# Moving the last RMS-norm rsqrt chains of each boundary from Pool to the Vector engine, and reordering boundary work on the Scalar and Vector engines

A Trainium2 kernel in raw Bass, reviewed for correctness before it was run.

## The reference

~~~python
import math
import jax, jax.numpy as jnp
from jax import lax
import numpy as np
D_MODEL = 1024
BATCH = 1
SEQ = 512
DEPTH = 2
GRID_W = 64
CTX_LEN = 256
ROPE_THETA = 10000.0
EPS = 1e-6
NEG_INF = -1e30
Q_BLOCK = 128
D_FF = 4 * D_MODEL
MLA_HEADS = 8
MLA_NOPE = 64
MLA_ROPE = 32
MLA_V = 64
MLA_Q_RANK = 256
MLA_KV_RANK = 128
MLA_SCALE = (MLA_NOPE + MLA_ROPE) ** -0.5
DIFF_HEADS = 4
DIFF_HD = 64
DIFF_SCALE = DIFF_HD ** -0.5
GQA_HEADS = 8
GQA_KV_HEADS = 2
GQA_GROUP = GQA_HEADS // GQA_KV_HEADS
GQA_HD = 64
NA_HEADS = 8
NA_HD = 64
NA_WIN_ROWS = 8
NA_WIN_COLS = 16
NA_COL_CHUNK = 16
NA_COL_BAND = NA_COL_CHUNK + NA_WIN_COLS
HEAD_SCALE = GQA_HD ** -0.5
EVEN_SPLITS = (MLA_Q_RANK, MLA_KV_RANK, MLA_ROPE,
               DIFF_HEADS * 2 * DIFF_HD, DIFF_HEADS * 2 * DIFF_HD, DIFF_HEADS * 2 * DIFF_HD)
EVEN_IN = sum(EVEN_SPLITS)
EVEN_MIX = MLA_HEADS * MLA_V + DIFF_HEADS * 2 * DIFF_HD
ODD_SPLITS = (GQA_HEADS * GQA_HD, GQA_KV_HEADS * GQA_HD, GQA_KV_HEADS * GQA_HD,
              NA_HEADS * NA_HD, NA_HEADS * NA_HD, NA_HEADS * NA_HD)
ODD_IN = sum(ODD_SPLITS)
ODD_MIX = GQA_HEADS * GQA_HD + NA_HEADS * NA_HD
kernel_name = 'hybrid_flow_backbone'
def rms_norm(x, g):
    xf = x.astype(jnp.float32)
    y = xf * lax.rsqrt(jnp.mean(xf * xf, axis=-1, keepdims=True) + EPS)
    return (y * g.astype(jnp.float32)).astype(x.dtype)
def modulate(u, shift, scale):
    return u * (1 + scale) + shift
def split_cols(p, sizes):
    return jnp.split(p, np.cumsum(sizes)[:-1].tolist(), axis=-1)
def axial_angles(seq_len, rot_dim):
    t = jnp.arange(seq_len, dtype=jnp.int32)
    row = (t // GRID_W).astype(jnp.float32)
    col = (t % GRID_W).astype(jnp.float32)
    n = rot_dim // 4
    inv = ROPE_THETA ** (-jnp.arange(n, dtype=jnp.float32) / n)
    return jnp.concatenate([row[:, None] * inv, col[:, None] * inv], axis=-1)
def apply_rope(x, ang):
    half = x.shape[-1] // 2
    shape = (1, ang.shape[0]) + (1,) * (x.ndim - 3) + (half,)
    cos = jnp.cos(ang).reshape(shape).astype(x.dtype)
    sin = jnp.sin(ang).reshape(shape).astype(x.dtype)
    x1, x2 = x[..., :half], x[..., half:]
    return jnp.concatenate([x1 * cos - x2 * sin, x2 * cos + x1 * sin], axis=-1)
def sweep_query_blocks(fn, *qs):
    b, s = qs[0].shape[:2]
    nb = s // Q_BLOCK
    blocks = tuple(jnp.moveaxis(q.reshape((b, nb, Q_BLOCK) + q.shape[2:]), 1, 0) for q in qs)
    out = lax.map(lambda a: fn(*a), blocks)
    out = jnp.moveaxis(out, 0, 1)
    return out.reshape((b, s) + out.shape[3:])
def attend_mla(q_nope, q_rope, k_nope, k_rope, v):
    s = (jnp.einsum('bqhd,bkhd->bhqk', q_nope, k_nope)
         + jnp.einsum('bqhr,bkr->bhqk', q_rope, k_rope)).astype(jnp.float32) * MLA_SCALE
    p = jax.nn.softmax(s, axis=-1).astype(v.dtype)
    return jnp.einsum('bhqk,bkhd->bqhd', p, v)
def attend_diff(q, k, v, lam):
    s = jnp.einsum('bqhmd,bkhmd->bhmqk', q, k).astype(jnp.float32) * DIFF_SCALE
    p = jax.nn.softmax(s, axis=-1)
    p = p[:, :, 0] - lam * p[:, :, 1]
    return jnp.einsum('bhqk,bkhv->bqhv', p.astype(v.dtype), v)
def attend_gqa(q, k, v):
    s = jnp.einsum('bqhgd,bkhd->bhgqk', q, k).astype(jnp.float32) * HEAD_SCALE
    p = jax.nn.softmax(s, axis=-1).astype(v.dtype)
    return jnp.einsum('bhgqk,bkhd->bqhgd', p, v)
def neighbourhood_attention(q, k, v, k_ctx, v_ctx, rpb):
    b, s, h, d = q.shape
    rows = s // GRID_W
    win_r = min(NA_WIN_ROWS, rows)
    n_chunks = GRID_W // NA_COL_CHUNK
    q_col = np.arange(GRID_W).reshape(n_chunks, NA_COL_CHUNK)
    band_start = np.clip(q_col[:, 0] - NA_WIN_COLS // 2, 0, GRID_W - NA_COL_BAND)
    key_col = band_start[:, None] + np.arange(NA_COL_BAND)
    win_start = np.clip(q_col - NA_WIN_COLS // 2, 0, GRID_W - NA_WIN_COLS)
    col_mask = ((key_col[:, None, :] >= win_start[..., None])
                & (key_col[:, None, :] < win_start[..., None] + NA_WIN_COLS))
    rel_col_idx = np.clip(key_col[:, None, :] - q_col[..., None] + NA_WIN_COLS - 1,
                          0, 2 * NA_WIN_COLS - 2)
    kg = k.reshape(b, rows, GRID_W, h, d)
    vg = v.reshape(b, rows, GRID_W, h, d)
    qg = q.reshape(b, rows, n_chunks, NA_COL_CHUNK, h, d)
    n_ctx = k_ctx.shape[1]
    def row_block(args):
        r, q_row = args
        r0 = jnp.clip(r - win_r // 2, 0, rows - win_r)
        k_band = lax.dynamic_slice_in_dim(kg, r0, win_r, axis=1)
        v_band = lax.dynamic_slice_in_dim(vg, r0, win_r, axis=1)
        k_sub = k_band[:, :, key_col]
        v_sub = v_band[:, :, key_col]
        s_loc = jnp.einsum('bjqhd,bijkhd->bhjqik', q_row, k_sub).astype(jnp.float32) * HEAD_SCALE
        rel_row = r0 + jnp.arange(win_r) - r + NA_WIN_ROWS - 1
        bias = rpb[:, rel_row[None, None, :, None], rel_col_idx[:, :, None, :]]
        s_loc = jnp.where(col_mask[:, :, None, :], s_loc + bias[None].astype(jnp.float32), NEG_INF)
        s_loc = s_loc.reshape(b, h, n_chunks, NA_COL_CHUNK, win_r * NA_COL_BAND)
        s_ctx = jnp.einsum('bjqhd,bkhd->bhjqk', q_row, k_ctx).astype(jnp.float32) * HEAD_SCALE
        p = jax.nn.softmax(jnp.concatenate([s_ctx, s_loc], axis=-1), axis=-1).astype(v.dtype)
        p_ctx = p[..., :n_ctx]
        p_loc = p[..., n_ctx:].reshape(b, h, n_chunks, NA_COL_CHUNK, win_r, NA_COL_BAND)
        return (jnp.einsum('bhjqk,bkhd->bjqhd', p_ctx, v_ctx)
                + jnp.einsum('bhjqik,bijkhd->bjqhd', p_loc, v_sub))
    out = lax.map(row_block, (jnp.arange(rows), jnp.moveaxis(qg, 1, 0)))
    return jnp.moveaxis(out, 0, 1).reshape(b, s, h, d)
def even_mixer(a_lat, a_ctx, w_in, w_out, mla_q_norm, mla_w_uq, mla_kv_norm, mla_w_ukv,
               diff_lambda, diff_subln, lam_init, ang_mla, ang_head, want_ctx):
    lp = diff_lambda.astype(jnp.float32)
    lam = jnp.exp(jnp.sum(lp[0] * lp[1])) - jnp.exp(jnp.sum(lp[2] * lp[3])) + lam_init
    def project(a, rope):
        b, t, _ = a.shape
        cq, ckv, kr, dq, dk, dv = split_cols(a @ w_in, EVEN_SPLITS)
        q = (rms_norm(cq, mla_q_norm) @ mla_w_uq).reshape(b, t, MLA_HEADS, MLA_NOPE + MLA_ROPE)
        kv = (rms_norm(ckv, mla_kv_norm) @ mla_w_ukv).reshape(b, t, MLA_HEADS, MLA_NOPE + MLA_V)
        qn, qr = q[..., :MLA_NOPE], q[..., MLA_NOPE:]
        kn, v = kv[..., :MLA_NOPE], kv[..., MLA_NOPE:]
        dq = dq.reshape(b, t, DIFF_HEADS, 2, DIFF_HD)
        dk = dk.reshape(b, t, DIFF_HEADS, 2, DIFF_HD)
        dv = dv.reshape(b, t, DIFF_HEADS, 2 * DIFF_HD)
        if rope:
            qr, kr = apply_rope(qr, ang_mla), apply_rope(kr, ang_mla)
            dq, dk = apply_rope(dq, ang_head), apply_rope(dk, ang_head)
        return qn, qr, kn, kr, v, dq, dk, dv
    def merge(o_mla, o_diff):
        b, t = o_mla.shape[:2]
        o_diff = rms_norm(o_diff, diff_subln) * (1.0 - lam_init)
        return jnp.concatenate([o_mla.reshape(b, t, -1), o_diff.reshape(b, t, -1)], axis=-1) @ w_out
    qn_c, qr_c, kn_c, kr_c, v_c, dq_c, dk_c, dv_c = project(a_ctx, False)
    qn, qr, kn, kr, v, dq, dk, dv = project(a_lat, True)
    cat = lambda u, w: jnp.concatenate([u, w], axis=1)
    kn_all, kr_all, v_all = cat(kn_c, kn), cat(kr_c, kr), cat(v_c, v)
    dk_all, dv_all = cat(dk_c, dk), cat(dv_c, dv)
    o_lat = merge(sweep_query_blocks(lambda a, b: attend_mla(a, b, kn_all, kr_all, v_all), qn, qr),
                  sweep_query_blocks(lambda a: attend_diff(a, dk_all, dv_all, lam), dq))
    o_ctx = None
    if want_ctx:
        o_ctx = merge(attend_mla(qn_c, qr_c, kn_c, kr_c, v_c), attend_diff(dq_c, dk_c, dv_c, lam))
    return o_lat, o_ctx
def odd_mixer(a_lat, a_ctx, w_in, w_out, gqa_qk_norm, na_rpb, ang_head, want_ctx):
    def project(a, rope):
        b, t, _ = a.shape
        gq, gk, gv, nq, nk, nv = split_cols(a @ w_in, ODD_SPLITS)
        gq = rms_norm(gq.reshape(b, t, GQA_KV_HEADS, GQA_GROUP, GQA_HD), gqa_qk_norm[0])
        gk = rms_norm(gk.reshape(b, t, GQA_KV_HEADS, GQA_HD), gqa_qk_norm[1])
        gv = gv.reshape(b, t, GQA_KV_HEADS, GQA_HD)
        nq = nq.reshape(b, t, NA_HEADS, NA_HD)
        nk = nk.reshape(b, t, NA_HEADS, NA_HD)
        nv = nv.reshape(b, t, NA_HEADS, NA_HD)
        if rope:
            gq, gk = apply_rope(gq, ang_head), apply_rope(gk, ang_head)
        return gq, gk, gv, nq, nk, nv
    def merge(o_gqa, o_na):
        b, t = o_gqa.shape[:2]
        return jnp.concatenate([o_gqa.reshape(b, t, -1), o_na.reshape(b, t, -1)], axis=-1) @ w_out
    gq_c, gk_c, gv_c, nq_c, nk_c, nv_c = project(a_ctx, False)
    gq, gk, gv, nq, nk, nv = project(a_lat, True)
    gk_all = jnp.concatenate([gk_c, gk], axis=1)
    gv_all = jnp.concatenate([gv_c, gv], axis=1)
    o_lat = merge(sweep_query_blocks(lambda a: attend_gqa(a, gk_all, gv_all), gq),
                  neighbourhood_attention(nq, nk, nv, nk_c, nv_c, na_rpb))
    o_ctx = None
    if want_ctx:
        o_ctx = merge(attend_gqa(gq_c, gk_c, gv_c), attend_gqa(nq_c[:, :, :, None], nk_c, nv_c))
    return o_lat, o_ctx
def channel_mixer(a, w1, w2):
    return jnp.square(jax.nn.relu(a @ w1)) @ w2
def setup_inputs(seed: int = 0) -> dict:
    key = jax.random.key(seed)
    ks = jax.random.split(key, 22)
    n_even, n_odd = (DEPTH + 1) // 2, DEPTH // 2
    f32 = jnp.float32
    nrm = lambda k, shape: jax.random.normal(k, shape, f32)
    lin = lambda k, shape, fan_in: nrm(k, shape) * fan_in ** -0.5
    gain = lambda k, shape: 1.0 + 0.02 * nrm(k, shape)
    return {
        'x': nrm(ks[0], (BATCH, SEQ, D_MODEL)),
        'c': nrm(ks[1], (BATCH, D_MODEL)),
        'ctx': nrm(ks[2], (BATCH, CTX_LEN, D_MODEL)),
        'c_ctx': nrm(ks[3], (D_MODEL,)),
        'w_ada': lin(ks[4], (DEPTH, D_MODEL, 6 * D_MODEL), D_MODEL),
        'b_ada': 0.01 * nrm(ks[5], (DEPTH, 6 * D_MODEL)),
        'norm_g': gain(ks[6], (DEPTH, 4, D_MODEL)),
        'w_ff1': lin(ks[7], (DEPTH, D_MODEL, D_FF), D_MODEL),
        'w_ff2': lin(ks[8], (DEPTH, D_FF, D_MODEL), D_FF),
        'w_in_even': lin(ks[9], (n_even, D_MODEL, EVEN_IN), D_MODEL),
        'w_out_even': lin(ks[10], (n_even, EVEN_MIX, D_MODEL), EVEN_MIX),
        'mla_q_norm': gain(ks[11], (n_even, MLA_Q_RANK)),
        'mla_w_uq': lin(ks[12], (n_even, MLA_Q_RANK, MLA_HEADS * (MLA_NOPE + MLA_ROPE)), MLA_Q_RANK),
        'mla_kv_norm': gain(ks[13], (n_even, MLA_KV_RANK)),
        'mla_w_ukv': lin(ks[14], (n_even, MLA_KV_RANK, MLA_HEADS * (MLA_NOPE + MLA_V)), MLA_KV_RANK),
        'diff_lambda': 0.1 * nrm(ks[15], (n_even, 4, DIFF_HD)),
        'diff_subln': gain(ks[16], (n_even, 2 * DIFF_HD)),
        'w_in_odd': lin(ks[17], (n_odd, D_MODEL, ODD_IN), D_MODEL),
        'w_out_odd': lin(ks[18], (n_odd, ODD_MIX, D_MODEL), ODD_MIX),
        'gqa_qk_norm': gain(ks[19], (n_odd, 2, GQA_HD)),
        'na_rpb': 0.1 * nrm(ks[20], (n_odd, NA_HEADS, 2 * NA_WIN_ROWS - 1, 2 * NA_WIN_COLS - 1)),
    }
def reference(x, c, ctx, c_ctx, w_ada, b_ada, norm_g, w_ff1, w_ff2,
              w_in_even, w_out_even, mla_q_norm, mla_w_uq, mla_kv_norm, mla_w_ukv,
              diff_lambda, diff_subln, w_in_odd, w_out_odd, gqa_qk_norm, na_rpb):
    seq = x.shape[1]
    ang_mla = axial_angles(seq, MLA_ROPE)
    ang_head = axial_angles(seq, GQA_HD)
    silu_c, silu_cc = jax.nn.silu(c), jax.nn.silu(c_ctx)
    h, hc = x, ctx
    for layer in range(DEPTH):
        want_ctx = layer < DEPTH - 1
        mod = jnp.split((silu_c @ w_ada[layer] + b_ada[layer])[:, None, :], 6, axis=-1)
        mod_c = jnp.split(silu_cc @ w_ada[layer] + b_ada[layer], 6, axis=-1)
        g = norm_g[layer]
        a_lat = modulate(rms_norm(h, g[0]), mod[0], mod[1])
        a_ctx = modulate(rms_norm(hc, g[0]), mod_c[0], mod_c[1])
        i = layer // 2
        if layer % 2 == 0:
            lam_init = 0.8 - 0.6 * math.exp(-0.3 * layer)
            o_lat, o_ctx = even_mixer(a_lat, a_ctx, w_in_even[i], w_out_even[i], mla_q_norm[i], mla_w_uq[i],
                                      mla_kv_norm[i], mla_w_ukv[i], diff_lambda[i], diff_subln[i],
                                      lam_init, ang_mla, ang_head, want_ctx)
        else:
            o_lat, o_ctx = odd_mixer(a_lat, a_ctx, w_in_odd[i], w_out_odd[i], gqa_qk_norm[i], na_rpb[i],
                                     ang_head, want_ctx)
        h = h + mod[2] * rms_norm(o_lat, g[1])
        f = channel_mixer(modulate(rms_norm(h, g[2]), mod[3], mod[4]), w_ff1[layer], w_ff2[layer])
        h = h + mod[5] * rms_norm(f, g[3])
        if want_ctx:
            hc = hc + mod_c[2] * rms_norm(o_ctx, g[1])
            fc = channel_mixer(modulate(rms_norm(hc, g[2]), mod_c[3], mod_c[4]), w_ff1[layer], w_ff2[layer])
            hc = hc + mod_c[5] * rms_norm(fc, g[3])
    return h
_drawn_inputs = setup_inputs
def setup_inputs(seed=0):
    import zlib
    import numpy as np
    out = dict(_drawn_inputs(seed))
    spreads = {}
    factors = {'b_ada': 2.724,
     'mla_q_norm': 8.0,
     'mla_kv_norm': 8.0,
     'diff_subln': 18.868,
     'gqa_qk_norm': 8.0,
     'na_rpb': 8.0}
    for name, (base, spread) in spreads.items():
        noise = np.random.default_rng([zlib.crc32(name.encode()), seed]).standard_normal(out[name].shape)
        drawn = base * np.exp(spread * noise) if base else spread * noise
        out[name] = __import__('jax').numpy.asarray(drawn.astype(out[name].dtype))
    for name, factor in factors.items():
        out[name] = (out[name] * factor).astype(out[name].dtype)
    return out
~~~

## The kernel before

This version passed the check below.

Parts that the change does not touch are left out, as marked.

~~~python
from contextlib import ExitStack
import numpy as np
import concourse.bass as bass
from concourse import mybir
F32 = mybir.dt.float32
F32R = mybir.dt.float32r
BF16 = mybir.dt.bfloat16
I32 = mybir.dt.int32
ALU = mybir.AluOpType
ACT = mybir.ActivationFunctionType
AX = mybir.AxisListType
P = 128
D = 1024
KT = D // P
SEQ, CTX = 512, 256
TOK = SEQ + CTX
NT, NTL = TOK // P, SEQ // P
DFF = 4 * D
GRID_W, ROWS = 64, 8
EPS = 1e-6
UW = 256
UE = KT * UW
MLA_H, NOPE, ROPE, QH = 8, 64, 32, 96
MLA_SCALE = float(QH) ** -0.5
HEAD_SCALE = 0.125
LAM_INIT = 0.8 - 0.6
CHUNKS, CC, BAND = 4, 16, 32
BAND_START = [min(max(CC * j - 8, 0), GRID_W - BAND) for j in range(CHUNKS)]
EVEN_STARTS = [0, 256, 416, 672, 928, 1184, 1440, 1696]
ODD_STARTS = [UW * u for u in range(9)]
ODD_KINDS = ["gq", "gq", "gkv", "nq", "nq", "nk", "nk", "nv", "nv"]
FF_CHUNKS = DFF // (2 * UW)
C_G, C_B, C_C, C_QG, C_KG, C_SUB, C_END = 0, 64, 160, 176, 178, 179, 180
K_ID, K_ONE, K_END = 0, 128, 256
T_CH, T_SH, T_CM, T_SM, T_END = 0, 32, 96, 112, 144
# ... lines 36 to 54 left out
def build(nc, x, ctx, cols, rows, consts, tables, na_bias, w_ada, w_ff1, w_ff2, w_in_even,
          w_out_even, w_uq, w_ukv, w_in_odd, w_out_odd, out):
    steps = [attention_steps(0), attention_steps(1)]
    jobs = side_jobs()
    def win(w, c0):
        return w.rearrange("(k p) n -> p k n", p=P)[:, :, c0:c0 + UW]
    loads = [("s", win(w_ada[0], UW * a)) for a in range(8)]
# ... lines 62 to 72 left out
    with ExitStack() as stack:
        sem = lambda name: stack.enter_context(nc.semaphore(name))
# ... lines 75 to 81 left out
        KB = 1024
# ... lines 83 to 85 left out
        H = at[0]
        h = place("h", [P, NT, D], F32)
        dqz = place("dqz", [P, 8, TOK], F32, H)
        A = at[0]
        ahi = place("ahi", [P, KT, TOK], F32R)
        alo = place("alo", [P, KT, TOK], F32R)
        B = at[0]
        xn = place("xn", [P, NT, D], F32)
        C = at[0]
# ... lines 95 to 119 left out
        G = at[0]
# ... lines 121 to 168 left out
        ps = stack.enter_context(nc.psum_tensor("ps", [P, 8 * 512], F32))
# ... lines 170 to 221 left out
        def group(name):
            tg_index[name] = len(tg_list)
            tg_list.append(name)
        def norm_groups(tag, nt):
# ... lines 226 to 253 left out
        for half in range(2):
            group(("gate10", 0, half))
        norm_groups("pre11", NTL)
        for half in range(2):
            group(("gate11", 0, half))
# ... lines 259 to 267 left out
        def wait_groups_before(eng, n):
            for mine in (True, False):
                last = [i for i in range(n) if copied_by_scalar(i) == mine]
                if last:
# ... lines 272 to 281 left out
        G_QR = G_IN0 + 8 * NT
        G_V = G_QR + NT
# ... lines 284 to 287 left out
        G_END = G_OUT1 + 4 * NTL
        n_steps0 = len(steps[0])
        s_first_, count = {}, 0
        for layer in range(2):
# ... lines 292 to 294 left out
        S_TOTAL = count
# ... lines 296 to 304 left out
        for t in range(4):
            job_index["head", 0, t] = job_count
            job_count += 1
        for here in jobs:
            for j in here:
                job_index[j] = job_count
                job_count += 1
        sq_index = {}
        sq_list = ([("pre00", t) for t in range(NT)] + [("cq", t) for t in range(NT)]
                   + [("ckv", t) for t in range(NT)] + [("diffnorm", i) for i in range(24)])
        for post, pre, nt in (("post00", "pre01", NT), ("post01", "pre10", NT), ("post10", "pre11", NTL),
                              ("post11", None, NTL)):
            for t in range(nt):
                sq_list.append((post, t))
                if pre and t % 2 == 0 and t:
                    sq_list += [(pre, t - 2), (pre, t - 1)]
            if pre:
                sq_list += [(pre, nt - 2), (pre, nt - 1)]
        for i, name in enumerate(sq_list):
            sq_index[name] = i
        rstd_index = {}
        for post, pre, nt in ((None, "pre00", NT), ("post00", "pre01", NT), ("post01", "pre10", NT),
                              ("post10", "pre11", NTL), ("post11", None, NTL)):
            for b in range(nt // 2):
                for name in (post, pre):
                    if name:
                        rstd_index[name, b] = len(rstd_index)
        XN = {"pre00": 0, "pre01": 6, "pre10": 12, "pre11": 18}
        RES = {"00": 0, "01": 6, "10": 12, "11": 16}
        TS = {"pre00": 0, "out0": 16, "pre01": 32, "pre10": 48, "out1": 64, "pre11": 72, "end": 80}
        NSTREAM = {"pre00": 2, "out0": 2, "pre01": 2, "pre10": 2, "out1": 1, "pre11": 1}
        POST = {"in0": 0, "qr": 6, "diffnorm": 7, "in1": 9}
        dg_index = {}
        for tag, layer in (("gate00", 0), ("gate01", 0), ("gate10", 1), ("gate11", 1)):
            for s in streams[layer]:
                for half in range(2):
                    dg_index[tag, s, half] = len(dg_index)
        def norm_list(tag):
            return [(k, s) for s in range(NSTREAM[tag]) for k in range(KT)]
        def group_bank(name):
            n = tg_index[name]
            return n % 4 if name[0] == "pre01" and name[2] == 1 else 4 + n % 4
        def step_info(layer, i):
            kind, hd, t = steps[layer][i]
            tcol = slice(P * t, P * t + P)
            keys = [(0, SEQ), (SEQ, TOK)] if (layer == 1 or t < NTL) else [(SEQ, TOK)]
            ktiles = list(range(NT)) if (layer == 1 or t < NTL) else list(range(NTL, NT))
            if kind == "mla":
                sc = [(qslot[0:QH, hd % 2, tcol], [kslot[0:QH, hd % 2, a:b] for a, b in keys])]
                vals = [vmla[:, k, P * (hd // 2):P * (hd // 2) + P] for k in ktiles]
                return sc, vals, otok[:, t, 64 * hd:64 * hd + 64]
# ... lines 356 to 377 left out
        def _(sp):
# ... lines 379 to 394 left out
            def ff_load(layer, kind, chunk, half, r, unit_before):
                if unit_before is not None:
                    sp.wait_ge(s_lo, unit_before + 1)
                if kind == 1:
# ... lines 399 to 470 left out
        def _(pe):
# ... lines 472 to 485 left out
            def gate_rows(tag, layer):
                for s in streams[layer]:
                    for half in range(2):
# ... lines 489 to 491 left out
                        pe.matmul(bank(4 + n % 4), ones, diag[:, 2 * s + half, :, :].rearrange("p a b -> p (a b)"),
                                  start=True, stop=True).then_inc(s_tg, 1)
            def three_pass(dst, lhs, rhs, first, last):
                pe.matmul(dst, lhs[0], rhs[0], start=first, stop=False)
# ... lines 496 to 525 left out
            def attention(layer):
# ... lines 527 to 545 left out
                def probs_t(i):
                    T = T0[layer] + i
# ... lines 548 to 562 left out
                def values(i):
                    T = T0[layer] + i
# ... lines 565 to 598 left out
            def ff(layer, w0):
# ... lines 600 to 604 left out
                def first_hidden(w, m0):
                    pe.wait_ge(s_lo, w + 1)
                    for s in streams_:
                        if s == 1:
                            norm_transposes(f"pre{layer}1", 1)
                        for mt in range(2):
# ... lines 611 to 615 left out
                            if s == streams_[-1]:
                                last.then_inc(s_f1, 1)
                def hidden(c_par, wpos, wdyn, m0, mdyn, first=False):
                    for half in range(1 if first else 0, 2):
                        w = wpos + half
                        pe.wait_ge(s_lo, w + 1 + wdyn)
                        for mt in range(2):
# ... lines 623 to 633 left out
                            last.then_inc(s_f1, 1)
                def down(c_par, wpos, wdyn, mdone, mdyn, g0, gdyn, first=False):
                    pe.wait_ge(s_ulo, mdone + mdyn)
                    for half in range(2):
# ... lines 638 to 726 left out
            for t in range(NT):
                pe.wait_ge(s_gf, g - 3)
                value_cols = wukv[:, :].rearrange("p (h c) -> p h c", c=P)[:, :, NOPE:P]
                pe.matmul(bank(g % 4), ckvT[:, P * t:P * t + P], value_cols, start=True, stop=True).then_inc(s_g, 1)
                g += 1
            pe.wait_ge(s_post, POST["qr"] + 1)
# ... lines 733 to 740 left out
            def output_projection(layer, w0, g):
                nt = NT if layer == 0 else NTL
                tag = f"out{layer}"
                pe.wait_ge(s_oe, T0[layer] + len(steps[layer]))
                if layer == 0:
                    pe.wait_ge(s_jobf, job_count)
# ... lines 747 to 773 left out
            norm_transposes("pre11", 0)
            wait_groups_before(pe, tg_index["pre11", KT - 1, 0] + 1)
            pe.wait_ge(s_gf, G_END)
            ff(1, W_FF1)
# ... lines 778 to 823 left out
        def group_in(name, dst):
            size = int(np.prod(dst.shape[1:]))
            src = bank(group_bank(name), size, dst.shape[0])
            if len(dst.shape) > 2 and name[0] == "out1":
                src = src.rearrange("p (j r c) -> p j r c", j=CHUNKS, r=ROWS)
            elif len(dst.shape) > 2:
                src = src.rearrange("p (r j c) -> p r j c", j=CHUNKS, r=ROWS)
            return src
# ... lines 832 to 867 left out
        def _(act):
            ac = [0]
            def split_hi(w, dyn=0, dyn_end=0, dyn_raw=0):
# ... lines 871 to 873 left out
                else:
                    act.wait_ge(s_raw[r % 2], 16 * (r // 2 - 2) + dyn_raw)
                if unit_before(w) is not None:
                    end, value = unit_end(unit_before(w))
                    act.wait_ge(end, value + dyn_end)
                act.activation(whi[wslot(w)][:, :, :], raw_slot(w)[:, :, :], ACT.Copy).then_inc(s_hi, 1)
            def square_sum(name, src, col, scratch=None):
                i = sq_index[name]
                if i > 0:
                    act.wait_ge(s_sq, i)
                scratch = junk if scratch is None else scratch
                act.activation(scratch[:, 0:src.shape[1]], src, ACT.Square,
                               accum_out=ss[:, col:col + 1]).then_inc(s_sq, 1)
            def pre_squares(tag, b):
                for t in (2 * b, 2 * b + 1):
                    if tag == "pre00":
                        act.wait_ge(s_x[b], 16)
                    else:
                        act.wait_ge(s_res, RES[{"pre01": "00", "pre10": "01", "pre11": "10"}[tag]] + t + 1)
                    square_sum((tag, t), h[:, t, :], 8 + t)
            def normalize(tag, b):
                act.wait_ge(s_rstd, rstd_index[tag, b] + 1)
                for t in (2 * b, 2 * b + 1):
                    act.activation(xn[:, t, :], h[:, t, :], ACT.Copy, scale=norm_rstd[:, 8 + t:9 + t]).then_inc(s_xn, 1)
            def boundary(post, pre, nt, next_unit, product):
                for t in range(nt):
                    if pre and t % 2 and t > 1:
                        normalize(pre, t // 2 - 1)
                    if t == nt - 1 and next_unit is not None:
                        product(t, 0)
                        split_hi(next_unit)
                        product(t, 1)
                    else:
                        product(t, 0)
                        product(t, 1)
                    square_sum((post, t), xn[:, t, :], t)
                    if pre and t % 2 == 0 and t:
                        pre_squares(pre, t // 2 - 1)
                if pre:
                    last = nt // 2 - 1
                    pre_squares(pre, last)
                    if nt > NTL:
                        split_groups(pre, 0, between=lambda: normalize(pre, last))
                        split_groups(pre, 1)
                    else:
                        normalize(pre, last)
                        split_groups(pre, 0)
            def copy_group(name):
                n = tg_index[name]
                if not copied_by_scalar(n) and not is_split_group(name):
                    return
                act.wait_ge(s_tg, n + 1)
                dst, scale, bias = group_out(name)
                src = group_in(name, dst)
                if is_split_group(name):
                    if ODD_KINDS[name[1]] == "gkv":
                        act.activation(dst, src, ACT.Copy).then_inc(s_hq, 1)
                    else:
                        e = 2 * (2 * name[1] + name[2])
                        act.activation(gq2[0:64, e, :], src[0:64], ACT.Copy, scale=scale)
                        act.activation(gq2[64:P, e + 1, :], src[64:P], ACT.Copy, scale=scale).then_inc(s_hq, 1)
                    return
                if is_query_pair(name):
                    zeroed(act, name)
                    act.activation(dst[0:64], src[0:64], ACT.Copy, scale=scale)
                    ins = act.activation(second_tile(name)[64:P], src[64:P], ACT.Copy, scale=scale)
                elif bias is not None:
                    ins = act.activation(dst, src, ACT.Identity, bias=bias, scale=scale)
                elif scale is not None:
                    ins = act.activation(dst, src, ACT.Copy, scale=scale)
                else:
                    ins = act.activation(dst, src, ACT.Copy)
                ins.then_inc(s_tga, 1)
            def split_groups(tag, s, between=None):
                hi, _ = split_target(tag)
                for k in range(KT + 1):
# ... lines 950 to 955 left out
                    if k >= 1:
                        n = tg_index[tag, k - 1, s]
                        wait_group_copied(act, n)
                        width = SEQ if s == 0 else CTX
                        act.activation(hi[:, k - 1, span(s)], tmp[:, n % 4, 0:width], ACT.Copy).then_inc(s_thi, 1)
            def side_copy(job):
                kind, a, t = job
                m = job_index[job]
                act.wait_ge(s_job, m + 1)
                if kind in ("ada", "flush"):
                    before = a if kind == "flush" else a - 1 if a not in (0, 8) else None
                    if before is not None:
                        ins = act.activation(mods4[:, 2 * before:2 * before + 2, :].rearrange("p a b -> p (a b)"),
                                             bank(7)[:, UW:UW + 8], ACT.Copy)
                    if kind == "ada":
                        ins = act.activation(modrow[a % 2][:, :], bank(7, UW, 4), ACT.Copy)
                    ins.then_inc(s_jobf, 1)
                else:
                    s = t % 2
# ... lines 975 to 978 left out
            def input_projection(layer, w0, g):
                n_units = 8 if layer == 0 else 9
                groups_of = inproj0 if layer == 0 else inproj1
                for u in range(n_units):
# ... lines 983 to 986 left out
                    for t in range(NT if layer == 0 else in1_tiles[u]):
                        act.wait_ge(s_g, g + 1)
                        src = bank(g % 4, UW)
                        if layer == 0:
                            if u < 2:
                                width = UW if u == 0 else P
                                square_sum((("cq", "ckv")[u], t), src[:, 0:width], 8 * u + t, junk2)
                            width = 160 if u == 1 else UW
                            dst = (stage[:, u % 2, t, 0:width] if u < 6 else
                                   dv[:, t, UW * (u - 6):UW * (u - 6) + UW])
                            act.activation(dst, src[:, 0:width], ACT.Copy).then_inc(s_gf, 1)
                        else:
                            kind = ODD_KINDS[u]
# ... lines 1000 to 1014 left out
            def attention(layer):
                owner = {}
                for i in range(len(steps[layer])):
                    for m in range(2 if steps[layer][i][0] == "diff" else 1):
                        owner[s_first_[layer, i] + m] = i
                def probs_b(i):
                    T = T0[layer] + i
                    _, vals, _ = step_info(layer, i)
                    act.wait_ge(s_t, T + 1)
                    if T >= 2:
                        act.wait_ge(s_pv, T - 1)
                    half = len(vals) // 2
                    n = len(vals) - half
                    act.activation(pT[:, T % 2, half:len(vals), :].rearrange("p a b -> p (a b)"),
                                   bank(5, P * n), ACT.Copy).then_inc(s_ptb, 1)
                def diff_squares(i):
# ... lines 1031 to 1063 left out
            def output_projection(layer, w0, g0):
                nt = NT if layer == 0 else NTL
                def product(g, t, u):
                    act.wait_ge(s_g, g + 1)
                    act.activation(xn[:, t, UW * u:UW * u + UW], bank(g % 4, UW), ACT.Copy).then_inc(s_gf, 1)
                def product_of_pair(t, half):
                    g = g0 + 2 * nt + 2 * t + half
# ... lines 1071 to 1082 left out
            def ff(layer):
                nt, f1b, f2b = steps_of_ff(layer)
                w0 = W_FF0 if layer == 0 else W_FF1
                width = TOK if layer == 0 else SEQ
                per = 2 * nt
                def hidden(m, dyn, free):
                    act.wait_ge(s_f1, m + 1 + dyn)
                    if m - f1b >= 2:
                        act.wait_ge(s_rsq, m - 1 + dyn)
                    act.activation(relu[:, m % 2, 0:width], ps[:, 512 * (4 + 2 * (m % 2)):512 * (4 + 2 * (m % 2)) + width],
                                   ACT.Relu).then_inc(s_relu, 1)
                    act.wait_ge(s_rsq, m + 1 + dyn)
                    if free is not None:
                        act.wait_ge(s_f2, free)
                    act.activation(uhi[:, m % 8, 0:width], rsq[:, m % 2, 0:width], ACT.Copy).then_inc(s_uhi, 1)
                def step(c, i=0, n=0):
                    q = w0 + 2 + 4 * (c - 1)
# ... lines 1100 to 1121 left out
                def summed(t, half):
                    if half:
                        act.wait_ge(s_f2f, f2b + 7 * per + 2 * t + 2)
                boundary(f"post{layer}1", "pre10" if layer == 0 else None, nt,
                         W_IN1 if layer == 0 else None, summed)
            act.wait_ge(s_small, 64)
# ... lines 1128 to 1168 left out
        def _(pool):
# ... lines 1170 to 1173 left out
            links = [0]
            def link(ins):
                links[0] += 1
                ins.then_inc(s_pool, 1)
                pool.wait_ge(s_pool, links[0])
            def chain(tag, b):
                pool.wait_ge(s_sq, sq_index[tag, 2 * b + 1] + 1)
                c0 = 2 * b + (8 if tag.startswith("pre") else 0)
                link(pool.tensor_scalar(pool_v[:, :], ss[:, c0:c0 + 2], 1.0 / D, EPS, ALU.mult, ALU.add))
                link(pool.tensor_scalar(pool_y[:, :].bitcast(I32), pool_v[:, :].bitcast(I32), -0.5,
                                        float(0x5f3759df), ALU.mult, ALU.add))
                for it in range(3):
                    link(pool.tensor_tensor(pool_a[:, :], pool_y[:, :], pool_y[:, :], ALU.mult))
                    link(pool.tensor_tensor(pool_a[:, :], pool_a[:, :], pool_v[:, :], ALU.mult))
                    link(pool.tensor_scalar(pool_a[:, :], pool_a[:, :], -0.5, 1.5, ALU.mult, ALU.add))
                    if it < 2:
                        link(pool.tensor_tensor(pool_y[:, :], pool_a[:, :], pool_y[:, :], ALU.mult))
                pool.tensor_tensor(norm_rstd[:, c0:c0 + 2], pool_a[:, :], pool_y[:, :],
                                   ALU.mult).then_inc(s_rstd, 1)
                pool.wait_ge(s_rstd, rstd_index[tag, b] + 1)
            for b in range(NT // 2):
                chain("pre00", b)
                for t in (2 * b, 2 * b + 1):
                    pool.tensor_scalar(xn[:, t, :], h[:, t, :], norm_rstd[:, 8 + t:9 + t], None,
                                       ALU.mult).then_inc(s_xn, 1)
            pool.wait_ge(s_xn, NT)
            zero_halves(dqz)
            for post, pre, nt in (("post00", "pre01", NT), ("post01", "pre10", NT)):
                for b in range(nt // 2):
                    chain(post, b)
                    chain(pre, b)
            pool.wait_ge(s_f2, 16 * NT)
            zero_halves(nqz)
            for b in range(NTL // 2):
                chain("post10", b)
                chain("pre11", b)
            for b in range(NTL // 2):
                chain("post11", b)
        @block.vector
        def _(dve):
            vc = [0]
            posts = [0]
            def link(ins):
                vc[0] += 1
                ins.then_inc(s_vc, 1)
                dve.wait_ge(s_vc, vc[0])
            def split_lo(w, dyn=0):
                dve.wait_ge(s_hi, w + 1 + dyn)
                dve.tensor_tensor(wlo[wslot(w)][:, :, :], raw_slot(w)[:, :, :], whi[wslot(w)][:, :, :].bitcast(F32),
                                  ALU.subtract).then_inc(s_lo, 1)
            def rsqrt_chain(c0, n, width):
                v, a, y = chv[:, c0:c0 + n], cha[:, c0:c0 + n], chy[:, c0:c0 + n]
                link(dve.tensor_scalar(v, ss[:, c0:c0 + n], 1.0 / width, EPS, ALU.mult, ALU.add))
                link(dve.tensor_scalar(y.bitcast(I32), v.bitcast(I32), -0.5, float(0x5f3759df), ALU.mult, ALU.add))
                for it in range(3):
                    out_ = rstd[:, c0:c0 + n] if it == 2 else y
                    link(dve.tensor_tensor(a, y, y, ALU.mult))
                    link(dve.scalar_tensor_tensor(out=a, in0=a, scalar=-0.5, in1=v, op0=ALU.mult, op1=ALU.mult))
                    link(dve.scalar_tensor_tensor(out=out_, in0=a, scalar=1.5, in1=y, op0=ALU.add, op1=ALU.mult))
            def copy_group(name):
                n = tg_index[name]
                if copied_by_scalar(n):
                    return
                dve.wait_ge(s_tg, n + 1)
                dst, scale, bias = group_out(name)
                src = group_in(name, dst)
                if is_split_group(name):
                    dve.wait_ge(s_hq, sum(is_split_group(g) for g in tg_list[:n + 1]))
                    if ODD_KINDS[name[1]] == "gkv":
                        ins = dve.tensor_tensor(gklo[:, name[2], span(name[3])], src, dst.bitcast(F32), ALU.subtract)
                    else:
                        e = 2 * (2 * name[1] + name[2])
                        dve.scalar_tensor_tensor(out=gq2[64:P, e, :], in0=src[0:64], scalar=scale,
                                                 in1=gq2[0:64, e, :].bitcast(F32), op0=ALU.mult, op1=ALU.subtract)
                        ins = dve.scalar_tensor_tensor(out=gq2[0:64, e + 1, :], in0=src[64:P], scalar=scale,
                                                       in1=gq2[64:P, e + 1, :].bitcast(F32), op0=ALU.mult,
                                                       op1=ALU.subtract)
                    ins.then_inc(s_tgd, 1)
                    return
                if is_query_pair(name):
                    zeroed(dve, name)
                    dve.tensor_scalar(dst[0:64], src[0:64], scale, None, ALU.mult)
                    ins = dve.tensor_scalar(second_tile(name)[64:P], src[64:P], scale, None, ALU.mult)
                elif bias is not None:
                    ins = dve.tensor_scalar(dst, src, scale, bias, ALU.mult, ALU.add)
                elif scale is not None:
                    ins = dve.tensor_scalar(dst, src, scale, None, ALU.mult)
                else:
                    ins = dve.tensor_copy(dst, src)
                ins.then_inc(s_tgd, 1)
            def split_groups(tag, s, between=None):
                hi, lo = split_target(tag)
                for k in range(KT + 2):
                    if k == KT // 2 and between:
                        between()
                    if k < KT and not copied_by_scalar(tg_index[tag, k, s]):
                        if k + KT * s >= 4:
                            dve.wait_ge(s_tlo, TS[tag] + KT * s + k - 3)
                        copy_group((tag, k, s))
                    if k >= 2:
                        n = tg_index[tag, k - 2, s]
                        width = SEQ if s == 0 else CTX
                        dve.wait_ge(s_thi, TS[tag] + KT * s + k - 1)
                        dve.tensor_tensor(lo[:, k - 2, span(s)], tmp[:, n % 4, 0:width],
                                          hi[:, k - 2, span(s)].bitcast(F32), ALU.subtract).then_inc(s_tlo, 1)
            def times_gate(post, t):
                dve.wait_ge(s_sq, sq_index[post, t] + 1)
                dve.tensor_tensor(xn[:, t, :], xn[:, t, :], gate[:, 0 if t < NTL else 1, :],
                                  ALU.mult).then_inc(s_gated, 1)
            def residual(post, b):
                res = RES[post[4:]]
                dve.wait_ge(s_rstd, rstd_index[post, b] + 1)
                dve.wait_ge(s_gated, res + 2 * b + 2)
                for t in (2 * b, 2 * b + 1):
                    dve.scalar_tensor_tensor(out=h[:, t, :], in0=xn[:, t, :], scalar=norm_rstd[:, t:t + 1],
                                             in1=h[:, t, :], op0=ALU.mult, op1=ALU.add).then_inc(s_res, 1)
            def boundary(post, pre, nt, next_unit, product):
                for t in range(nt):
                    product(t)
                    if t == 0:
                        wait_groups_before(dve, tg_index["gate" + post[4:], 0 if nt == NTL else 1, 1] + 1)
                        if post == "post00":
                            for loaded in s_x:
                                dve.wait_ge(loaded, 32)
                    else:
                        times_gate(post, t - 1)
                    if t % 2 == 0 and t:
                        residual(post, t // 2 - 1)
                if next_unit is not None:
                    split_lo(next_unit)
                times_gate(post, nt - 1)
                residual(post, nt // 2 - 1)
                if pre:
                    for s in range(2 if nt > NTL else 1):
                        split_groups(pre, s)
            def gate_diagonals(tag, layer, sub):
                for s in streams[layer]:
                    for half in range(2):
                        col = gcol[:, layer, sub, 4 * half:4 * half + 4, s]
                        dve.tensor_tensor(diag[:, 2 * s + half, :, :], ident.unsqueeze(1).broadcast_to([P, 4, P]),
                                          col.unsqueeze(2).broadcast_to([P, 4, P]), ALU.mult).then_inc(s_dg, 1)
            def modulation(lo_, hi_):
                link(dve.tensor_tensor(mods[:, lo_:hi_, :], mods4[:, lo_:hi_, 0:2], mods4[:, lo_:hi_, 2:4], ALU.add))
                link(dve.tensor_tensor(mods[:, lo_:hi_, :], mods[:, lo_:hi_, :],
                                       colv[:, C_B + lo_:C_B + hi_].unsqueeze(2).broadcast_to([P, hi_ - lo_, 2]),
                                       ALU.add))
            def gain(layer, i):
                return colv[:, C_G + 32 * layer + 8 * i:C_G + 32 * layer + 8 * i + 8].unsqueeze(2).broadcast_to([P, KT, 2])
            def scale_columns(layer, sub):
                m0 = 48 * layer + 24 * sub + 8
                return dve.scalar_tensor_tensor(out=scl[:, layer, sub, :, :], in0=mods[:, m0:m0 + 8, :], scalar=1.0,
                                                in1=gain(layer, 2 * sub), op0=ALU.add, op1=ALU.mult)
            def gate_columns(layer, sub):
                m0 = 48 * layer + 24 * sub + 16
                return dve.tensor_tensor(gcol[:, layer, sub, :, :], mods[:, m0:m0 + 8, :], gain(layer, 2 * sub + 1),
                                         ALU.mult)
            def rope(sl, blocks, half, cos, sin):
                x4 = sl.rearrange("p (b t c) -> p b t c", b=blocks, t=2)
# ... lines 1332 to 1340 left out
                link(dve.tensor_tensor(v2, swapped, sinb, ALU.mult))
                link(dve.tensor_tensor(sl, rt1[:, 0:n], rt2[:, 0:n], ALU.add))
            def stage_ready():
                dve.tensor_copy(token[:, :], ident[:, 0:1]).then_inc(s_post, 1)
# ... lines 1345 to 1351 left out
            def process_even(u):
                dve.wait_ge(s_gf, G_IN0 + NT * (u + 1))
                if u < 2:
                    width = UW if u == 0 else P
                    rsqrt_chain(8 * u, NT, width)
                    for t in range(NT):
                        dve.tensor_scalar(stage[:, u, t, 0:width], stage[:, u, t, 0:width],
                                          rstd[:, 8 * u + t:8 * u + t + 1], None, ALU.mult)
                    if u == 1:
                        for t in range(NTL):
# ... lines 1362 to 1366 left out
            def process_odd(u):
# ... lines 1368 to 1372 left out
                if kind in ("gq", "gkv"):
# ... lines 1374 to 1380 left out
                    link(dve.tensor_tensor(sq, blocks, blocks, ALU.mult))
                    link(dve.tensor_reduce(sums, sq, AX.X, ALU.add))
                    rsqrt_chain(0, nt * nb, 64)
                    factors = rstd[:, 0:nt * nb].rearrange("p (t b) -> p t b", b=nb).unsqueeze(3).broadcast_to([P, nt, nb, 64])
                    link(dve.tensor_tensor(blocks, blocks, factors, ALU.mult))
                    for t in range(nt):
                        one = stage[:, u % 2, t, 0:w].rearrange("p (b c) -> p b c", c=64)
                        ins = dve.tensor_tensor(one, one, gains, ALU.mult)
                        if t < nt - 1:
                            continue
                        link(ins)
                    for t in range(NTL):
                        head_rope(u % 2, t, nb)
# ... lines 1394 to 1407 left out
            def attention(layer):
                def maxima(i):
                    kind, hd, t = steps[layer][i]
                    sc, _, _ = step_info(layer, i)
                    for m, (q, ks) in enumerate(sc):
                        s = s_first_[layer, i] + m
                        width = sum(width_of(k) for k in ks)
                        src = ps[:, 1024 * (s % 2):1024 * (s % 2) + width]
                        dve.wait_ge(s_s, s + 1)
                        if kind == "na":
                            r = bias_raw[t]
                            if hd == 0:
                                wait_raw(dve, r)
                            link(dve.tensor_tensor(src[:, 0:UW], src[:, 0:UW], raw[r % 2][:, hd, :], ALU.add))
                        dve.tensor_reduce(nmax[:, s % 4:s % 4 + 1], src, AX.X, ALU.max,
                                          negate=True).then_inc(s_mx, 1)
                def combine(i):
                    _, vals, _ = step_info(layer, i)
# ... lines 1426 to 1432 left out
                    dve.scalar_tensor_tensor(out=prob[:, a, 0:w], in0=prob[:, b, 0:w], scalar=ratio[:, :],
                                             in1=prob[:, a, 0:w], op0=ALU.mult, op1=ALU.add).then_inc(s_pc, 1)
                def probs_a(i):
                    T = T0[layer] + i
# ... lines 1437 to 1443 left out
                def output(i):
                    T = T0[layer] + i
# ... lines 1446 to 1488 left out
            def ff(layer):
# ... lines 1490 to 1493 left out
                def hidden(m, dyn):
# ... lines 1495 to 1500 left out
                    dve.tensor_tensor(ulo[:, m % 8, 0:width], rsq[:, m % 2, 0:width],
                                      uhi[:, m % 8, 0:width].bitcast(F32), ALU.subtract).then_inc(s_ulo, 1)
                def down(g, half, dyn, first=False):
                    for t in range(nt):
                        dve.wait_ge(s_f2, g + t + 1 + dyn)
# ... lines 1506 to 1508 left out
                        else:
                            dve.wait_ge(s_f2f, g + t - per + 1 + dyn)
                            dve.tensor_tensor(dst, dst, bank((g + t) % 4), ALU.add).then_inc(s_f2f, 1)
                def step(c, i=0, n=0, first=False):
                    q = w0 + 2 + 4 * (c - 1)
                    f1d, f2d = i * (4 * n), i * (per * n)
# ... lines 1515 to 1537 left out
                def last_down(t):
                    for half in range(2):
# ... lines 1540 to 1542 left out
                        dst = xn[:, t, 512 * half:512 * half + 512]
                        dve.tensor_tensor(dst, dst, bank(g % 4), ALU.add).then_inc(s_f2f, 1)
                boundary(f"post{layer}1", "pre10" if layer == 0 else None, nt,
                         W_IN1 if layer == 0 else None, last_down)
# ... lines 1547 to 1589 left out
            def diff_norm(s):
                if s == 0:
                    dve.wait_ge(s_sq, sq_index["diffnorm", 23] + 1)
                    rsqrt_chain(0, 24, P)
                for t in tiles(s):
# ... lines 1595 to 1642 left out
def kernel(**inputs):
# ... lines 1644 to 1661 left out
    for name, v in arrays.items():
        v = np.ascontiguousarray(v)
        feeds[f"in_{name}"] = v
        args.append(nc.dram_tensor(f"in_{name}", v.shape, mybir.dt.from_np(v.dtype), kind="ExternalInput").ap())
    args.append(nc.dram_tensor("out_h", (1, SEQ, D), F32, kind="ExternalOutput").ap())
# ... lines 1667 to 1669 left out
~~~

## The change

At each block boundary the last pair of tiles has an exposed chain: square sums, rsqrt on Pool, residual, then the next norm. The change computes the last `post` rsqrt of every boundary on the Vector engine inside `residual`, and also the last `pre11` rsqrt, so the slower Pool hop leaves that tail. The splitting of the next weight unit and the early `normalize` calls move behind the products and the residual, so the tail work is issued first. `rstd_index` and the Pool loops are renumbered to match.

~~~diff
--- before.py
+++ after.py
@@ -325,11 +325,12 @@
         rstd_index = {}
         for post, pre, nt in ((None, "pre00", NT), ("post00", "pre01", NT), ("post01", "pre10", NT),
                               ("post10", "pre11", NTL), ("post11", None, NTL)):
             for b in range(nt // 2):
-                for name in (post, pre):
-                    if name:
-                        rstd_index[name, b] = len(rstd_index)
+                if post and b < nt // 2 - 1:
+                    rstd_index[post, b] = len(rstd_index)
+                if pre:
+                    rstd_index[pre, b] = len(rstd_index)
         XN = {"pre00": 0, "pre01": 6, "pre10": 12, "pre11": 18}
         RES = {"00": 0, "01": 6, "10": 12, "11": 16}
         TS = {"pre00": 0, "out0": 16, "pre01": 32, "pre10": 48, "out1": 64, "pre11": 72, "end": 80}
         NSTREAM = {"pre00": 2, "out0": 2, "pre01": 2, "pre10": 2, "out1": 1, "pre11": 1}
@@ -896,18 +897,15 @@
                 for t in (2 * b, 2 * b + 1):
                     act.activation(xn[:, t, :], h[:, t, :], ACT.Copy, scale=norm_rstd[:, 8 + t:9 + t]).then_inc(s_xn, 1)
             def boundary(post, pre, nt, next_unit, product):
                 for t in range(nt):
+                    product(t, 0)
+                    product(t, 1)
+                    square_sum((post, t), xn[:, t, :], t)
                     if pre and t % 2 and t > 1:
                         normalize(pre, t // 2 - 1)
                     if t == nt - 1 and next_unit is not None:
-                        product(t, 0)
                         split_hi(next_unit)
-                        product(t, 1)
-                    else:
-                        product(t, 0)
-                        product(t, 1)
-                    square_sum((post, t), xn[:, t, :], t)
                     if pre and t % 2 == 0 and t:
                         pre_squares(pre, t // 2 - 1)
                 if pre:
                     last = nt // 2 - 1
@@ -1199,17 +1197,16 @@
             pool.wait_ge(s_xn, NT)
             zero_halves(dqz)
             for post, pre, nt in (("post00", "pre01", NT), ("post01", "pre10", NT)):
                 for b in range(nt // 2):
-                    chain(post, b)
+                    if b < nt // 2 - 1:
+                        chain(post, b)
                     chain(pre, b)
             pool.wait_ge(s_f2, 16 * NT)
             zero_halves(nqz)
-            for b in range(NTL // 2):
-                chain("post10", b)
-                chain("pre11", b)
-            for b in range(NTL // 2):
-                chain("post11", b)
+            for tag in ("post10", "pre11", "post11"):
+                for b in range(NTL // 2 - 1):
+                    chain(tag, b)
         @block.vector
         def _(dve):
             vc = [0]
             posts = [0]
@@ -1220,17 +1217,21 @@
             def split_lo(w, dyn=0):
                 dve.wait_ge(s_hi, w + 1 + dyn)
                 dve.tensor_tensor(wlo[wslot(w)][:, :, :], raw_slot(w)[:, :, :], whi[wslot(w)][:, :, :].bitcast(F32),
                                   ALU.subtract).then_inc(s_lo, 1)
-            def rsqrt_chain(c0, n, width):
+            def rsqrt_chain(c0, n, width, dst=None, signal=False):
                 v, a, y = chv[:, c0:c0 + n], cha[:, c0:c0 + n], chy[:, c0:c0 + n]
                 link(dve.tensor_scalar(v, ss[:, c0:c0 + n], 1.0 / width, EPS, ALU.mult, ALU.add))
                 link(dve.tensor_scalar(y.bitcast(I32), v.bitcast(I32), -0.5, float(0x5f3759df), ALU.mult, ALU.add))
                 for it in range(3):
-                    out_ = rstd[:, c0:c0 + n] if it == 2 else y
+                    out_ = y if it < 2 else (rstd if dst is None else dst)[:, c0:c0 + n]
                     link(dve.tensor_tensor(a, y, y, ALU.mult))
                     link(dve.scalar_tensor_tensor(out=a, in0=a, scalar=-0.5, in1=v, op0=ALU.mult, op1=ALU.mult))
-                    link(dve.scalar_tensor_tensor(out=out_, in0=a, scalar=1.5, in1=y, op0=ALU.add, op1=ALU.mult))
+                    ins = dve.scalar_tensor_tensor(out=out_, in0=a, scalar=1.5, in1=y, op0=ALU.add, op1=ALU.mult)
+                    if signal and it == 2:
+                        ins.then_inc(s_rstd, 1)
+                    else:
+                        link(ins)
             def copy_group(name):
                 n = tg_index[name]
                 if copied_by_scalar(n):
                     return
@@ -1281,9 +1282,12 @@
                 dve.tensor_tensor(xn[:, t, :], xn[:, t, :], gate[:, 0 if t < NTL else 1, :],
                                   ALU.mult).then_inc(s_gated, 1)
             def residual(post, b):
                 res = RES[post[4:]]
-                dve.wait_ge(s_rstd, rstd_index[post, b] + 1)
+                if (post, b) in rstd_index:
+                    dve.wait_ge(s_rstd, rstd_index[post, b] + 1)
+                else:
+                    rsqrt_chain(2 * b, 2, D, norm_rstd)
                 dve.wait_ge(s_gated, res + 2 * b + 2)
                 for t in (2 * b, 2 * b + 1):
                     dve.scalar_tensor_tensor(out=h[:, t, :], in0=xn[:, t, :], scalar=norm_rstd[:, t:t + 1],
                                              in1=h[:, t, :], op0=ALU.mult, op1=ALU.add).then_inc(s_res, 1)
@@ -1298,13 +1302,16 @@
                     else:
                         times_gate(post, t - 1)
                     if t % 2 == 0 and t:
                         residual(post, t // 2 - 1)
+                times_gate(post, nt - 1)
+                residual(post, nt // 2 - 1)
                 if next_unit is not None:
                     split_lo(next_unit)
-                times_gate(post, nt - 1)
-                residual(post, nt // 2 - 1)
                 if pre:
+                    if nt == NTL:
+                        dve.wait_ge(s_sq, sq_index[pre, nt - 1] + 1)
+                        rsqrt_chain(8 + nt - 2, 2, D, norm_rstd, signal=True)
                     for s in range(2 if nt > NTL else 1):
                         split_groups(pre, s)
             def gate_diagonals(tag, layer, sub):
                 for s in streams[layer]:
~~~

## The check

The check is the build for the chip, then a run in the instruction-level simulator with its race detector on. The run must end, and the outputs must be finite and agree with the reference within bounds. The ways it can end:

A. it passes
B. a data race: two accesses to the same memory (SBUF, PSUM or DRAM) that nothing orders, a PSUM bank conflict among them
C. a semaphore race: a wait that different increments can meet, or an increment or clear that is not ordered with a wait and can change what the wait sees
D. deadlock or hang: instructions wait on each other for ever, whether the build finds the cycle, the simulator stops, or the run times out
E. NaN or inf turns up in an output or on the way
F. wrong values: finite, but they differ from the reference by more than the check allows
G. a read of memory that was never written or still holds another tile's data, or an access out of bounds
H. the build refuses the kernel: no space, an operand or instruction that the hardware rules do not allow, or a check of the builder such as low-precision accumulation
I. the chip stops the program with an error

## The review, before the run

**Numbering of `s_rstd`.** `pre00` takes values 1–3.
- The post00/pre01 boundary now gives post0, pre0, post1, pre1, pre2. Pool runs `if b < nt // 2 - 1: chain(post, b)` then `chain(pre, b)`, which is the same order and the same five increments. post01/pre10 repeats this, reaching 13.
- With `nt = 4` the index gives post10/0 = 14, pre11/0 = 15, pre11/1 = 16, post11/0 = 17. Pool's tag loop issues 14, 15 and 17. The Vector engine issues 16 through `signal=True`.

**Two engines incrementing `s_rstd`.** This is the place that deserves the least trust.
- Can 16 arrive before 15? The Vector engine first waits on `sq_index[pre, nt - 1] + 1`, the square of `pre11` tile 3. The Scalar engine issues that square after `normalize("pre11", 0)` at t = 3, which waits for 15. So 15 comes first.
- Can 17 arrive before 16? `chain("post11", 0)` waits for the square of post11 tile 1. The Scalar engine reaches it only after `normalize("pre11", 1)`, which waits for 16.
- The four increments form one ordered chain, so no wait can be met by a different set. `s_xn` already has Pool and Scalar increments ordered in the same way.

**Inputs of the new Vector chains.**
- `rsqrt_chain(2 * b, 2, D, norm_rstd)` reads `ss[:, 2b:2b+2]`. The `times_gate(post, nt - 1)` just before it waits for the last post square. `square_sum` waits `s_sq >= i`, so the earlier square is done too.
- For `pre11`, `c0 = 8 + 4 - 2 = 10`. Columns 10 and 11 are the ones `pre_squares` fills and `normalize` reads.

**Outputs.**
- In `residual` the final write is linked, so the pointer-scalar read of `norm_rstd` has a semaphore wait, which the Trainium skill's VectorE page requires even on one engine.
- With `signal`, only the Scalar engine reads the result, after its wait on `s_rstd`. `vc` is not advanced for that instruction, so later links stay exact.

**Reuse of columns.**
- `norm_rstd[:, 4:6]` now has only the Vector engine as writer.
- Columns 2:4 in post10 were last written by Pool for post01/1, which the Vector engine waited for and read itself.
- Columns 10:12 were last read by `normalize("pre10", 1)`, long before through `s_xn` and the transposes.
- The next Scalar write of `ss[:, 4]` or `ss[:, 2]` comes in a later boundary, after `pre_squares` has waited on `s_res`.
- The scratch `chv`, `cha`, `chy` is used by the Vector engine alone in the code shown and already serves 24 columns. Its placement is not shown, so an overlay with a live buffer is a small remaining risk. By the time the last residual runs, all products of the boundary have finished.

**Deadlock.**
- Scalar at t = 3 or 5: products, post square, `normalize`, then `split_hi`. `normalize(pre, 0)` needs the squares issued at t = 2, and `normalize(pre, 1)` needs those issued at t = 4.
- Vector: the last `times_gate` and `residual` need only the last post square, issued before `split_hi`. Then `split_lo` waits for `s_hi`, and the Scalar engine needs nothing from `split_lo` before that.
- The last `pre_squares` waits for `s_res`, now produced earlier. In post10 the Vector engine waits for those squares, and the Scalar engine then waits for value 16. There is no cycle.
- `split_hi` and `split_lo` only move later. They formerly ran with the last products already independent of them, and the PE needs that unit only in the following block.

**Order of squares.** The Scalar engine still issues post t, then pre t−2 and t−1 on even t, which matches `sq_list`. `normalize` at t writes tiles t−3 and t−2 of `xn`, never tile t.

**Numerics.** The seed and three Newton steps match Pool's, with `1/D`. The same int32 view already runs on the Vector engine in `process_even`.

**Build.** No `rstd_index` key that the shown code reads is missing: `residual` tests membership, and every `pre` key exists.

Chances: A 0.87, B 0.04, C 0.03, D 0.03, E 0.005, F 0.01, G 0.005, H 0.01, I 0.
Forecast: A.

## The result

The version passed the check.

## Which parts matter

Each of these was run through the same check:

- the change without its part at lines 329 to 331 (from `for name in (post, pre):`) of the kernel before: deadlocked ("DeadlockException: Deadlock detected! / simulate(): machine quiescent with 49 timeline(s) still parked — deadlock: /   core 0 I-12113: parked on SemWait { wait: SyncWait { sync_type: semaphore, id: 142, ant_name: Some("residual_added"), wait_mode: sem_ge_imm, wait_value: Some(5), wait_reg: None }, receive_overhead_ns: 4 }")
- the change without its part at lines 1229 to 1232 (from `out_ = rstd[:, c0:c0 + n] if it == 2 else y`) of the kernel before: read memory that it had not written, or went out of bounds ("RuntimeError: Attempt to read data for sbuf tensor norm_rstd_130 (id: 87) accessed memory that's uninitialized")

## Why

**Shape of the change.** The last `post` chain of each boundary leaves Pool and runs in the Vector engine's `residual`. The last `pre11` chain moves to the Vector engine's `boundary` and raises `s_rstd` itself. Four places must agree on which chains count: `rstd_index`, the Pool loops, the branch `if (post, b) in rstd_index:`, and the chain called with `signal=True`.

**The numbering.**
- `pre00` takes values 1 to 3.
- The first boundary adds post0, pre0, post1, pre1, pre2, reaching 8. The second repeats the pattern and reaches 13.
- Then post10/0 is 14, pre11/0 is 15, pre11/1 is 16 and post11/0 is 17.

Pool issues all of these except 16, and in that order.

**The run without the renumbering.** This run decides that place. The old index gives `("post00", 2)` the wait value 8, and the membership test is then always true, so the Vector engine waits instead of computing.

Pool's shortened loop has raised `s_rstd` to 7 when it enters `chain("pre01", 2)`. In code order:
- The Vector engine stands at the wait for 8 in `residual("post00", 2)`.
- The Scalar engine stands later in its boundary code, in `pre_squares("pre01", 2)`. It waits for `RES["00"] + 4 + 1 = 5` on `s_res`, which only that residual raises.
- Pool waits in its chain for the square of `pre01` tile 5, which the Scalar engine has not reached.

The Vector engine therefore waits for Pool, Pool for the Scalar engine, and the Scalar engine for the Vector engine. The message names `residual_added` with `wait_value: Some(5)`, which fits this count.

**The destination.** `rsqrt_chain(2 * b, 2, D, norm_rstd)` must write `norm_rstd`, not the default `rstd`. Pool no longer writes columns 4:6, so the Vector engine is their only writer. With the old body left in `rsqrt_chain`, the `dst` argument is ignored. The run then stopped on `norm_rstd_130`, "accessed memory that's uninitialized". By count, the first reader is the residual of `post00`, `b = 2`. In the four-tile boundaries the same slip would have read old finite columns 2:4; that was not run.

**The increment shared by two engines.** A second engine on `s_rstd` is safe only while 15, 16 and 17 come in that order.
- The Vector engine raises 16 after `dve.wait_ge(s_sq, sq_index[pre, nt - 1] + 1)`. The Scalar engine issues that square after `normalize("pre11", 0)`, which waits for 15.
- Pool's 17 needs post11 squares, which come after `normalize("pre11", 1)`, and that waits for 16.

Dropping the `s_sq` wait would have removed this route to the first order (a `split_lo` in that boundary could give another, but its `next_unit` is not shown) and left the chain's read of `ss` unordered against the `pre11` squares; not run.

**Same-engine order.** In `residual` the last chain write goes through `link(ins)`, so the pointer scalar is read after a semaphore wait. The Trainium skill's "VectorE: DVE Perf Modes" page says such a read can be stale without one. The `signal` write is not linked, but its reader is the Scalar engine, which waits on `s_rstd`. The next Vector chain, in `residual("post11", 1)`, uses columns 2:4 of `cha` and `chy`, not columns 10:12, and comes after post11 squares, which lie behind that same wait.

**The reordering.** The last `times_gate` and `residual` wait on another engine only for the last post square, and the Scalar engine now issues that square before `split_hi`. `split_lo` follows the residual and waits only on `s_hi`.

**Not settled.** No run leaves out the reordering, the shortened Pool loops, or the `pre11` chain on the Vector engine alone. Whether the old order would also pass beside the new chains was not run. No timing is shown.

## On a chip

The pass does not show that the tail is shorter on a chip, since no timing is printed. The seed goes through an int32 view with fp32 arithmetic, so its low bits depend on the engine's conversion; moving some chains from Pool to the Vector engine relies on the Vector engine's seed also being close enough for three Newton steps, which the code assumes and no chip run here shows.

## The review in hindsight

The forecast was right. The step that decided it was counting `s_rstd` as one sequence over all boundaries and then asking whether 16 can come before 15, or 17 before 16. Both answers were closed by a named wait, and the column check (`ss[:, 2b:2b+2]`, `c0 = 10`) closed the inputs.

The review called the increments from two engines the least trusted place. The two runs with a part left out fall elsewhere: on the agreement between `rstd_index` and the Pool loops, and on the `dst` of the chain. It had checked both, noting that Pool runs "the same order and the same five increments" and that `norm_rstd[:, 4:6]` now has the Vector engine as its only writer.

One small gap: for the unlinked `signal` write it showed that `vc` stays exact, but not why the next chain cannot disturb its reads of `cha` and `chy`. The next chain works in columns 2:4 of that scratch and this one in columns 10:12; the wait for 16 in `normalize("pre11", 1)` also lies between them.

## What to carry to other kernels

When work moves from one engine to another, recount the shared semaphore from zero: the index table, the loops that increment and the branches that wait must all name the same set. Here a stale table alone deadlocked the kernel. Check also that the moved code writes the buffer the old engine wrote; columns the old engine no longer fills may have no other writer, or may still hold values from an earlier use. If two engines now raise one semaphore, show that no wait on it can be met by a different set of increments, for example by naming, for each adjacent pair of values raised by different engines, the wait that forces the order.
